# A change to a kernel

A Trainium2 kernel in Tile. Each change is traced through the code before it is run; then its result is given, and at the end why.

## The inputs

From the reference program:

~~~python
D_MODEL = 1024
BATCH = 1
SEQ = 512
DEPTH = 2
N_MIXERS = 3
N_MLA_LAYERS = (DEPTH + N_MIXERS - 1) // N_MIXERS
N_MLSTM_LAYERS = (DEPTH + N_MIXERS - 2) // N_MIXERS
N_RWKV_LAYERS = DEPTH // N_MIXERS
RMS_EPS = 1e-6
FFN_HIDDEN = 2816
MLA_HEADS = 8
MLA_Q_RANK = 512
MLA_KV_RANK = 256
MLA_NOPE = 128
MLA_ROPE = 64
MLA_V = 128
ROPE_THETA = 10000.0
Q_BLOCK = 128
MLSTM_HEADS = 8
MLSTM_QK = 64
MLSTM_V = 128
MLSTM_CONV = 4
MLSTM_CHUNK = 64
RWKV_HEAD = 64
RWKV_HEADS = D_MODEL // RWKV_HEAD
RWKV_DECAY_LORA = 64
RWKV_A_LORA = 64
RWKV_GATE_LORA = 128
RWKV_GN_EPS = 64e-5
kernel_name = 'hybrid_mla_mlstm_rwkv7_macaron'
F32 = jnp.float32
~~~

The reference program's inputs, by name, type and shape:

~~~text
x: float32 [1, 512, 1024]
positions: int32 [1, 512]
ffn_norm: float32 [2, 2, 1024]
ffn_w_gate: float32 [2, 2, 1024, 2816]
ffn_w_up: float32 [2, 2, 1024, 2816]
ffn_w_down: float32 [2, 2, 2816, 1024]
mix_norm: float32 [2, 1024]
final_norm: float32 [1024]
mla_w_a: float32 [1, 1024, 832]
mla_q_norm: float32 [1, 512]
mla_w_qb: float32 [1, 512, 1536]
mla_kv_norm: float32 [1, 256]
mla_w_kvb: float32 [1, 256, 2048]
mla_w_o: float32 [1, 1024, 1024]
ml_w_in: float32 [1, 1024, 3088]
ml_b_if: float32 [1, 16]
ml_conv_w: float32 [1, 4, 1024]
ml_conv_b: float32 [1, 1024]
ml_out_norm: float32 [1, 1024]
ml_w_o: float32 [1, 1024, 1024]
rw_mu: float32 [0, 6, 1024]
rw_w_r: float32 [0, 1024, 1024]
rw_w_k: float32 [0, 1024, 1024]
rw_w_v: float32 [0, 1024, 1024]
rw_w0: float32 [0, 1024]
rw_w1: float32 [0, 1024, 64]
rw_w2: float32 [0, 64, 1024]
rw_a0: float32 [0, 1024]
rw_a1: float32 [0, 1024, 64]
rw_a2: float32 [0, 64, 1024]
rw_g1: float32 [0, 1024, 128]
rw_g2: float32 [0, 128, 1024]
rw_k_k: float32 [0, 1024]
rw_k_a: float32 [0, 1024]
rw_r_k: float32 [0, 16, 64]
rw_ln_w: float32 [0, 1024]
rw_ln_b: float32 [0, 1024]
rw_w_o: float32 [0, 1024, 1024]
~~~

## The kernel

This version passes the check below. Parts that the changes do not touch are left out, as marked.

~~~python
from contextlib import ExitStack
import numpy as np
import concourse.bacc as bacc
import concourse.bass as bass
import concourse.tile as tile
from concourse import mybir
from concourse.bass_utils import run_bass_kernel_spmd
F32 = mybir.dt.float32
F32R = mybir.dt.float32r
BF16 = mybir.dt.bfloat16
I32 = mybir.dt.int32
AF = mybir.ActivationFunctionType
ALU = mybir.AluOpType
AX = mybir.AxisListType
P = 128
T = 512
D = 1024
ND = D // P
NT = T // P
NF = 22
H = 8
W = 1024
NU = NF // 2
NB = 2
ARENA = 28
LOADS = 2
AHEAD = 2
WARM = 36
EPS = 1e-6
V_FFN = 0
V_MIX = V_FFN + 4 * ND
V_FIN = V_MIX + 2 * ND
V_QN = V_FIN + ND
V_KVN = V_QN + 4
V_CONVW = V_KVN + 2
V_CONVB = V_CONVW + 4 * ND
V_BIF = V_CONVB + ND
V_ON = V_BIF + 1
V_END = V_ON + ND
class Trunk:
    def __init__(self, ctx, tc, t, out):
        self.tc, self.nc, self.t, self.out = tc, tc.nc, t, out
        self.const = ctx.enter_context(tc.tile_pool(name="const", bufs=1))
        self.wp = ctx.enter_context(tc.tile_pool(name="wp", bufs=3))
        self.tmp = ctx.enter_context(tc.tile_pool(name="tmp", bufs=8))
        self.small = ctx.enter_context(tc.tile_pool(name="small", bufs=2))
        self.ps = ctx.enter_context(tc.tile_pool(name="ps", bufs=6, space=bass.MemoryType.PSUM))
        self.ps2 = ctx.enter_context(tc.tile_pool(name="ps2", bufs=2, space=bass.MemoryType.PSUM))
        self.arena = ctx.enter_context(tc.tile_pool(name="arena", bufs=ARENA))
        self.x = [self.const.tile([P, T], F32, name=f"x{d}") for d in range(ND)]
        self.chunks, self.loads, self.loaded, self.split, self.made = [], [], [], [], {}
        self.first = 0
    def duo(self, name="pr", dt=F32R):
        return self.arena.tile([P, W], dt, name=name, tag="duo")
    def pair(self, name="pr"):
        d = self.duo(name)
        return d[:, :T], d[:, T:]
    def bank(self, name="mm"):
        return self.ps.tile([P, T], F32, name=name, tag="mm")
    def t512(self, name="t"):
        return self.tmp.tile([P, T], F32, name=name, tag="t")
    def load_later(self, name, step=W, pool=None, plus=None):
        self.loads.append((name, [(a, min(a + step, W)) for a in range(0, W, step)], pool, plus))
        return "load", len(self.loads) - 1
    def plan(self, name, n=W, src=None):
        if src is None:
            src = self.load_later(name)
            self.loads[-1] = name, [(0, n)], None, None
        self.chunks.append((name, n, src))
    def load_pieces(self):
        name, pieces, pool, plus = self.loads[len(self.loaded)]
        def row(name, *at):
            ap = self.t[name]
            for j in at:
                ap = ap[j]
            return ap
        ap = row(*name)
        raw = self.duo(pool, F32) if pool else self.wp.tile([P, W], F32, name="raw", tag="raw")
        self.loaded.append(raw)
        for a, b in pieces:
            self.nc.sync.dma_start(out=raw[:, a:b], in_=ap[:, a:b])
            yield
        if plus:
            self.nc.gpsimd.dma_start(out=raw, in_=row(*plus), accum_op=ALU.add)
    def load_to(self, n):
        while len(self.loaded) < min(n, len(self.loads)):
            list(self.load_pieces())
    def value(self, src):
        if src[0] == "load":
            self.first = max(self.first, src[1] + 1)
            self.load_to(self.first)
            return self.loaded[src[1]]
        if src[1] not in self.made:
            _, n, a, b, new = src
            a, b = self.value(a), self.value(b)
            t = self.duo("sum", F32) if new else b
            self.nc.vector.tensor_tensor(out=t, in0=a, in1=b, op=ALU.add)
            self.made[n] = t
        return self.made[src[1]]
    def split_pieces(self, pieces, ahead=True):
        _, n, src = self.chunks[len(self.split)]
        raw = self.value(src)
        hi = self.wp.tile([P, W], F32R, name="whi", tag="whi")
        lo = self.wp.tile([P, W], F32R, name="wlo", tag="wlo")
        self.split.append((hi, lo))
        for a, b in pieces or [(0, n)]:
            self.nc.scalar.copy(out=hi[:, a:b], in_=raw[:, a:b])
            self.nc.vector.tensor_tensor(out=lo[:, a:b], in0=raw[:, a:b], in1=hi[:, a:b].bitcast(F32),
                                         op=ALU.subtract)
            yield
        if ahead:
            self.load_to(self.first + LOADS)
    def split_next(self):
        if len(self.split) < len(self.chunks):
            list(self.split_pieces(None))
    def defer(self, n, step):
        self.later.append((self.used + n, step))
    def weights(self, *name):
        i = self.used
        assert self.chunks[i][0] == name, (self.chunks[i], name)
        self.used += 1
        for at in [x for x in self.later if x[0] <= self.used]:
            self.later.remove(at)
            at[1]()
        while len(self.split) <= min(i + AHEAD, len(self.chunks) - 1):
            self.split_next()
        hi, lo = self.split[i]
        return lambda c, n=P: (hi[:, c:c + n], lo[:, c:c + n])
    def mm3(self, out, lhs, rhs, start, stop):
        mm = self.nc.tensor.matmul
        mm(out, lhs[0], rhs[0], start=start, stop=False)
        mm(out, lhs[0], rhs[1], start=False, stop=False)
        mm(out, lhs[1], rhs[0], start=False, stop=stop)
    def mm3_(self, out, pairs, start, stop):
        for n, (a, b) in enumerate(pairs):
            self.nc.tensor.matmul(out, a, b, start=start and n == 0, stop=stop and n == len(pairs) - 1)
    def split_to(self, pr, src, scale=None):
        hi, lo = pr
        if scale is None:
            self.nc.scalar.copy(out=hi, in_=src)
            self.nc.vector.tensor_tensor(out=lo, in0=src, in1=hi.bitcast(F32), op=ALU.subtract)
        else:
            self.nc.scalar.activation(hi, src, AF.Identity, scale=scale)
            self.nc.vector.scalar_tensor_tensor(out=lo, in0=src, scalar=scale, in1=hi.bitcast(F32),
                                                op0=ALU.mult, op1=ALU.subtract)
    def project(self, w, bank):
        for k in range(ND):
            self.mm3(bank, w(k * P), self.xg[k], k == 0, k == ND - 1)
    def project2(self, w, bank):
        hi, lo = (a.rearrange("p (k m) -> p k m", k=ND)[:, :, 64:] for a in w(0, W))
        self.nc.scalar.copy(out=hi, in_=lo.bitcast(F32))
        for k in range(ND):
            for i in range(2):
                self.nc.tensor.matmul(bank, w(k * P)[0], self.xg[k][i], start=k + i == 0, stop=k + i == ND)
    def vec(self, c):
        return self.par[:, c:c + 1]
    def norm_begin(self, gcol):
        self.xg = [None] * ND
        self.gcol = gcol
        self.acc = self.small.tile([P, T], F32, name="acc", tag="acc", bufs=2)
        self.nacc = 0
    def norm_split(self, d):
        self.xg[d] = self.pair()
        self.split_to(self.xg[d], self.x[d], self.vec(self.gcol + d))
    def norm_square(self, d):
        self.square(self.acc, self.x[d], self.nacc == 0)
        self.nacc += 1
    def norm_tile(self, d):
        if self.gcol is not None:
            self.norm_split(d)
        self.norm_square(d)
    def square(self, acc, src, first):
        if first:
            self.nc.scalar.activation(acc, src, AF.Square)
        else:
            sq = self.t512("sq")
            self.nc.scalar.activation(sq, src, AF.Square)
            self.nc.vector.tensor_tensor(out=acc, in0=acc, in1=sq, op=ALU.add)
    def rstd(self, acc, n, times=None):
        st = self.ps2.tile([P, T], F32, name="st", tag="st")
        for q in range(NT):
            self.nc.tensor.matmul(st[:, q:q + 1], acc[:, q * P:(q + 1) * P], self.ones[:, 0:1], start=True, stop=True)
        ms = self.small.tile([P, NT], F32, name="ms", tag="ms")
# ... lines 184 to 188 left out
        r = self.small.tile([P, NT], F32, name="r", tag="r", bufs=6)
        self.nc.gpsimd.tensor_tensor(out=r, in0=ms, in1=self.mhalf[:, 0:NT], op=ALU.pow)
        return r
    def spread(self, r):
        hi = self.small.tile([P, NT], F32R, name="rh", tag="rh")
        lo = self.small.tile([P, NT], F32, name="rl", tag="rl")
        self.split_to((hi, lo), r)
        bc = self.ps2.tile([P, T], F32, name="bc", tag="st")
        for n, part in enumerate((hi.bitcast(F32), lo)):
            diag = self.tmp.tile([P, T], F32R, name="diag", tag="t")
# ... lines 199 to 204 left out
    def along(self, r, name="rb"):
        rb = self.small.tile([P, T], F32, name=name, tag="rb", bufs=2)
        self.nc.scalar.copy(out=rb, in_=self.spread(r))
        return rb
    def begin(self, gcol):
# ... lines 210 to 212 left out
        self.mhalf = self.const.tile([P, NT], F32, name="mhalf")
        nc.vector.memset(self.mhalf, -0.5)
        warm = self.small.tile([P, P], BF16, name="warm", tag="warm", bufs=1)
        nc.vector.memset(warm, 0.0)
        nc.scalar.copy(out=warm[:, 0:1], in_=warm[:, 1:2])
        idle = self.ps2.tile([P, T], F32, name="idle", tag="st")
        for i in range(WARM):
            nc.tensor.matmul(idle[:, 0:P], warm, warm, start=True, stop=True)
        self.par = self.const.tile([P, V_END], F32, name="par")
        nc.gpsimd.dma_start(out=self.par, in_=self.t["vecs"])
        cst = self.const.tile([P, self.t["cst"].shape[1]], F32, name="cst")
# ... lines 224 to 229 left out
        self.sign = cst[:, 4 * P + 1:4 * P + 2]
# ... lines 231 to 245 left out
    def constants(self):
        nc = self.nc
        self.onesr = self.const.tile([P, P], F32R, name="onesr")
        nc.scalar.copy(out=self.onesr, in_=self.ones)
        self.pick = self.const.tile([P, P + 40], F32R, name="pick")
        nc.gpsimd.memset(self.pick.bitcast(F32), 0.0)
        nc.gpsimd.memset(self.pick[:, 39:40].bitcast(F32), 1.0)
        self.selr = self.const.tile([P, 8], F32R, name="selr")
        nc.scalar.copy(out=self.selr, in_=self.sel)
        self.identb = self.const.tile([P, P], BF16, name="identb")
        nc.scalar.copy(out=self.identb, in_=self.ident)
        self.maskb = self.const.tile([P, P], BF16, name="maskb")
        nc.scalar.copy(out=self.maskb, in_=self.mask)
    def stats(self):
        while self.todo:
            self.norm_square(self.todo.pop(0))
        r = self.rstd(self.acc, D)
        return r, self.along(r)
    def normed_blocks(self, rb):
        nc = self.nc
        v = nc.vector
        ops = self.ops = {}
        def block(c, n):
            b = self.duo("xn", F32)
            for k in range(4):
                t = slice(n * 256, n * 256 + 256)
                v.scalar_tensor_tensor(out=b[:, k * 256:k * 256 + 256], in0=self.x[4 * c + k][:, t],
                                       scalar=self.vec(self.gcol_now + 4 * c + k), in1=rb[:, t],
                                       op0=ALU.mult, op1=ALU.mult)
            return b
        def split(p, b):
            ops[p] = self.duo(f"b{p}h"), self.duo(f"b{p}l")
            self.split_to(ops[p], b)
        b11 = block(0, 0)
        yield
        split(1, b11)
        yield
        b12 = block(0, 1)
        yield
        b22 = block(1, 1)
        yield
        t3 = self.duo("t3", F32)
        v.tensor_tensor(out=t3, in0=b22, in1=b12, op=ALU.subtract)
        v.tensor_tensor(out=b12, in0=b11, in1=b12, op=ALU.subtract)
        yield
        v.tensor_tensor(out=b11, in0=t3, in1=b11, op=ALU.add)
        split(6, b11)
        yield
        split(5, b12)
        yield
        split(7, t3)
        yield
        b21 = block(1, 0)
        yield
        split(2, b21)
        yield
        split(3, b22)
        yield
        v.tensor_tensor(out=b11, in0=b11, in1=b21, op=ALU.subtract)
        split(4, b11)
        yield
    def plain(self, f, j, half, xg, act):
        nc = self.nc
        g, u = self.bank("g"), self.bank("u")
        for k0 in range(0, ND, 4):
            w = self.weights("wgc", f, j, half, k0 // 4)
            for k in range(4):
                for b, o in ((g, 0), (u, P)):
                    self.mm3(b, w(k * 256 + o), xg[k0 + k], k0 + k == 0, k0 + k == ND - 1)
        if j + half == 0:
            if f == 0:
                self.constants()
            _, self.rb = self.stats()
            steps = self.normed_blocks(self.rb)
            for i in range(12):
                self.defer(1 + i // 2, lambda: next(steps))
        gr, ur = self.t512("gr"), self.t512("ur")
        nc.vector.tensor_tensor(out=gr, in0=g, in1=self.rb, op=ALU.mult)
        nc.vector.tensor_tensor(out=ur, in0=u, in1=self.rb, op=ALU.mult)
        nc.scalar.activation(gr, gr, AF.Silu)
        nc.vector.tensor_tensor(out=act, in0=gr, in1=ur, op=ALU.mult)
    def seven(self, act):
        nc = self.nc
        v = nc.vector
        HT = T // 2
        mm = nc.tensor.matmul
        def product(bank, p, first, last):
            w = self.weights("st", p)
            bh, bl = self.ops[p]
            for e in range(2):
                out = bank[:, e * HT:e * HT + HT]
                for k in range(4):
                    wh, wl = w(e * T + k * P)
                    b = slice(k * HT, k * HT + HT)
                    mm(out, wh, bh[:, b], start=first and e + k == 0, stop=False, skip_group_check=True)
                    mm(out, wh, bl[:, b], start=False, stop=False, skip_group_check=True)
                    mm(out, wl, bh[:, b], start=False, stop=last and e + k == 4, skip_group_check=True)
        def finish(c, dst):
            s = self.t512("sg")[:, :HT]
            nc.scalar.activation(s, c[:, :HT], AF.Silu)
            v.tensor_tensor(out=dst, in0=s, in1=c[:, HT:], op=ALU.mult)
        bx, by, bz, bw = (self.bank(n) for n in ("px", "py", "pz", "pw"))
        product(bx, 1, True, False)
        u2 = self.t512("u2")
        nc.scalar.copy(out=u2, in_=bx)
        product(by, 6, True, True)
        v.tensor_tensor(out=u2, in0=u2, in1=by, op=ALU.subtract)
        product(bz, 5, True, False)
        u4 = self.t512("u4")
        v.tensor_tensor(out=u4, in0=u2, in1=bz, op=ALU.add)
        product(bw, 7, True, False)
        v.scalar_tensor_tensor(out=u4, in0=bw, scalar=-1.0, in1=u4, op0=ALU.mult, op1=ALU.subtract)
        finish(u4, act[:, T + HT:])
        product(bx, 2, False, True)
        finish(bx, act[:, :HT])
        product(bz, 3, False, True)
        c12 = self.t512("c12")
        v.tensor_tensor(out=c12, in0=u2, in1=bz, op=ALU.add)
        finish(c12, act[:, HT:T])
        product(bw, 4, False, True)
        v.scalar_tensor_tensor(out=u2, in0=bw, scalar=-1.0, in1=u2, op0=ALU.mult, op1=ALU.subtract)
        finish(u2, act[:, T:T + HT])
    def ffn(self, f, next_gain):
        nc = self.nc
        xg = self.xg
        self.gcol_now = self.gcol
        acts, parts = [], []
        for j in range(NU):
            act = self.duo("act", F32)
            acts.append(act)
            if j < NB:
                for half in range(2):
                    self.plain(f, j, half, xg, act[:, half * T:half * T + T])
            else:
                self.seven(act)
        self.norm_begin(next_gain)
        def part(c):
            parts.append((self.duo("ah"), self.duo("al")))
            self.split_to(parts[c], acts[c])
        part(0)
        for h in range(2):
            banks = [self.bank(f"y{d}") for d in range(4)]
            ws = []
            if h and f == 0:
                steps = self.angles()
                for i in range(8):
                    self.defer(1 + i, lambda: next(steps))
            for c in range(NU):
                if h == 0 and c < NU - 1:
                    part(c + 1)
                ws.append(self.weights("wdn", f, h, c))
                a = [tuple(p[:, i * T:i * T + T] for p in parts[c]) for i in range(2)]
                if c < NU - 2:
                    for i in range(2):
                        for d in range(4):
                            self.mm3(banks[d], ws[-1](i * T + d * P), a[i], c + i == 0, False)
            for d in range(4):
                for i in range(4):
                    a = tuple(p[:, i % 2 * T:i % 2 * T + T] for p in parts[NU - 2 + i // 2])
                    self.mm3(banks[d], ws[-2 + i // 2](i % 2 * T + d * P), a, False, i == 3)
                x = self.x[4 * h + d]
                nc.vector.scalar_tensor_tensor(out=x, in0=banks[d], scalar=0.5, in1=x, op0=ALU.mult, op1=ALU.add)
                self.norm_tile(4 * h + d)
    def plan_ffn(self, f):
        for j in range(NB):
            for half in range(2):
                for k in range(2):
                    self.plan(("wgc", f, j, half, k))
        for j in range(NU - NB):
            a11, a21, a22, a12 = (("wgs", f, j, i) for i in range(4))
            s1 = self.load_later(a22, pool="sum", plus=a21)
            b11 = self.load_later(a11)
            s3 = self.load_later(a21, plus=a11)
            a11 = b11
            a12 = self.load_later(a12, pool="raw")
            a22 = self.load_later(a22)
            n = 2 * (f * NU + j)
            s2 = "sum", n, a11, s1, True
            s4 = "sum", n + 1, a12, s2, False
            for p, src in ((1, a11), (6, s2), (5, s1), (7, s3), (2, a12), (3, s4), (4, a22)):
                self.plan(("st", p), W, src)
        for h in range(2):
            for c in range(NU):
                self.plan(("wdn", f, h, c))
    def angles(self):
        nc = self.nc
        v = nc.vector
        pos = self.tmp.tile([P, T], I32, name="pos", tag="t")
        nc.gpsimd.dma_start(out=pos, in_=self.t["pos"].broadcast_to([P, T]))
        r = self.t512("r")
        v.tensor_scalar(r, pos, self.invf, None, ALU.mult)
        parts, rest = [], 2 * np.pi
        for _ in range(5):
            m, e = np.frexp(rest)
            c = float(np.ldexp(np.floor(np.ldexp(m, 12)), e - 12))
            parts.append(c)
            rest -= c
        big = 1.5 * 2.0 ** 23
        ns = []
        yield
        for bits in (20, 10, 0):
            n = self.t512("n")
            v.tensor_scalar(n, r, 0.5 / np.pi / 2.0 ** bits, big, ALU.mult, ALU.add)
            v.tensor_scalar(n, n, big, 2.0 ** bits, ALU.subtract, ALU.mult)
            for c in parts[:2]:
                v.scalar_tensor_tensor(out=r, in0=n, scalar=-c, in1=r, op0=ALU.mult, op1=ALU.add)
            ns.append(n)
            yield
        for c in parts[2:]:
            for n in ns:
                v.scalar_tensor_tensor(out=r, in0=n, scalar=-c, in1=r, op0=ALU.mult, op1=ALU.add)
            yield
        v.tensor_scalar(r, r, np.pi - 1e-6, -(np.pi - 1e-6), ALU.min, ALU.max)
        self.cos = self.small.tile([P, T], F32, name="cos", tag="hold", bufs=5)
        self.sin = self.small.tile([P, T], F32, name="sin", tag="hold", bufs=5)
        nc.scalar.activation(self.sin, r, AF.Sin, scale=self.sign)
        h = self.t512("h")
        nc.scalar.activation(h, r, AF.Sin, scale=0.5)
        v.tensor_tensor(out=h, in0=h, in1=h, op=ALU.mult)
        v.tensor_scalar(self.cos, h, -2.0, 1.0, ALU.mult, ALU.add)
        yield
    def rope(self, bank, cos, sin):
        nc = self.nc
        sw, t = self.t512("sw"), self.t512("t")
        for a in range(0, P, 32):
            b = a ^ 32
            nc.scalar.copy(out=sw[a:a + 32], in_=bank[b:b + 32])
        nc.vector.tensor_tensor(out=t, in0=bank, in1=cos, op=ALU.mult)
        nc.vector.tensor_tensor(out=sw, in0=sw, in1=sin, op=ALU.mult)
        nc.vector.tensor_tensor(out=t, in0=t, in1=sw, op=ALU.add)
        return t
    def halves(self, hi, lo, src):
        for (h, a), (l, _) in zip(hi, lo):
            self.nc.scalar.copy(out=h, in_=src[a])
            self.nc.vector.tensor_tensor(out=l, in0=src[a], in1=h.bitcast(F32), op=ALU.subtract)
    def scaled(self, pr, bank, by):
        t = self.t512("sc")
        self.nc.vector.tensor_tensor(out=t, in0=bank, in1=by, op=ALU.mult)
        self.split_to(pr, t)
    def mla(self, next_gain):
        nc = self.nc
        v = nc.vector
        xg = self.xg
        acc = [self.small.tile([P, T], F32, name=f"acc{i}", tag="acc", bufs=2) for i in range(2)]
        A, B = slice(0, 64), slice(64, P)
        def latent(i):
            b = self.bank("lat")
            self.project(self.weights("wa", i), b)
            return b
        def gained(b, a, col, first):
            f = self.t512("lat")
            nc.scalar.activation(f, b, AF.Identity, scale=self.vec(col))
            self.square(a, b, first)
            return f
        def normed(fs, by):
            prs = [self.pair() for _ in fs]
            for pr, f in zip(prs, fs):
                v.tensor_tensor(out=f, in0=f, in1=by, op=ALU.mult)
                self.split_to(pr, f)
            return prs
        def small(name):
            return self.small.tile([P, NT], F32, name=name, tag=name, bufs=1)
# ... lines 508 to 531 left out
        kns, qns, qrs, vs, outs = {}, {}, {}, {}, {}
        def project_k(p):
            chunk["kv"] = w = self.weights("wkv", p)
            for e in range(2):
                b = self.bank("kn")
                for k in range(2):
                    self.mm3(b, w(e * 256 + k * P), ckv[k], k == 0, k == 1)
                kns[2 * p + e] = self.pair()
                self.split_to(kns[2 * p + e], b)
# ... lines 541 to 553 left out
        def project_qn(p):
            w = self.weights("wqn", p)
            for e in range(2):
                b = self.bank("qn")
                for k in range(4):
                    self.mm3(b, w(e * T + k * P), cq[k], k == 0, k == 3)
                qns[2 * p + e] = self.pair()
                self.split_to(qns[2 * p + e], b)
        def project_qr(p):
            w = self.weights("wqr", p)
            b = self.bank("qr")
            for k in range(4):
                self.mm3(b, w(k * P), cq[k], k == 0, k == 3)
            qrs[p] = qr = self.pair()
            t = self.rope(b, self.cos, self.sin)
            self.halves([(qr[0][A], A), (qr[1][B], B)], [(qr[0][B], A), (qr[1][A], B)], t)
# ... lines 570 to 582 left out
        def scores(h):
# ... lines 584 to 586 left out
            for i in range(NT):
# ... lines 588 to 594 left out
                mx = self.small.tile([P, 3], F32, name="mx", tag="mx", bufs=6)
# ... lines 596 to 603 left out
        def turn(h):
            banks = [self.bank("pt"), self.bank("pt"), self.ps2.tile([P, T], F32, name="pt", tag="st")]
            for i in range(NT):
                for j in range(i + 1):
                    b, c = place[j]
                    c += (i - j) * P
                    nc.tensor.transpose(out=banks[b][:, c:c + P], in_=probs[h][i][:, j * P:(j + 1) * P],
                                        identity=self.ident)
            pts[h] = [self.pair() for _ in range(3)]
            for b, pr, n in zip(banks, pts[h], (512, 512, 256)):
                self.split_to((pr[0][:, :n], pr[1][:, :n]), b[:, :n])
        def mix(h):
            b = self.ps2.tile([P, T], F32, name="o", tag="st")
# ... lines 617 to 626 left out
            self.split_to(outs[h], b)
        def out(part, i):
            self.mix_out("wo", part, i, outs)
        fill = [[(project_v, 2)], [(project_qr, 2)], [(project_qn, 2)],
# ... lines 631 to 646 left out
    def plan_mla(self):
        for i in range(7):
            self.plan(("wa", i))
        def kv(p):
            self.plan(("wkv", p))
        def q(p):
            self.plan(("wqr", p), 512)
            self.plan(("wqn", p))
        kv(0), kv(1), kv(2), q(0), q(1), q(2), kv(3), q(3)
        for part in range(2):
            for i in range(4):
                self.plan(("wo", part, i))
    def mlstm(self, next_gain):
        nc = self.nc
        v, s = nc.vector, nc.scalar
        xg = self.xg
# ... lines 663 to 667 left out
        A, B = slice(0, 64), slice(64, P)
        def conv(i):
            b = self.bank("qk")
            self.project(self.weights("wqk", i), b)
            p, y = self.t512("p"), self.t512("conv")
            v.tensor_tensor(out=p, in0=b, in1=rb, op=ALU.mult)
            v.tensor_scalar(y, p, self.vec(V_CONVW + 3 * ND + i), self.vec(V_CONVB + i), ALU.mult, ALU.add)
            for j in range(1, 4):
                v.scalar_tensor_tensor(out=y[:, j:], in0=p[:, :T - j], scalar=self.vec(V_CONVW + (3 - j) * ND + i),
                                       in1=y[:, j:], op0=ALU.mult, op1=ALU.add)
            s.activation(y, y, AF.Silu)
            pr = self.pair()
            if i < 4:
                qz = self.pair("qz")
                for z, e, o in ((qz[0], A, B), (qz[1], B, A)):
                    nc.gpsimd.memset(z[o].bitcast(F32), 0.0)
                    s.copy(out=z[e], in_=y[e])
                s.copy(out=pr[0][B], in_=y[A])
                s.copy(out=pr[1][A], in_=y[B])
                v.tensor_tensor(out=pr[0][A], in0=y[A], in1=qz[0][A].bitcast(F32), op=ALU.subtract)
                v.tensor_tensor(out=pr[1][B], in0=y[B], in1=qz[1][B].bitcast(F32), op=ALU.subtract)
                pr = pr + qz
            else:
                self.halves([(pr[0][A], A), (pr[1][B], B)], [(pr[0][B], A), (pr[1][A], B)], y)
            qk[i] = pr
        vs = {}
        def values(half):
            banks = [self.bank("v") for _ in range(NT)]
            for c in range(4):
# ... lines 697 to 707 left out
        tiles = lambda a: a.rearrange("p (a b) -> p a b", a=NT)
        def turn(bank, c, src, row=0):
            n, m = src.shape
            nc.tensor.transpose(out=bank[0:m, c:c + n], in_=src, identity=self.ident[row:row + n, row:row + n])
        def small(name, n=32):
            return self.small.tile([P, n], F32, name=name, tag=name, bufs=1)
# ... lines 714 to 741 left out
        em = self.small.tile([P, T], F32, name="em", tag="rb", bufs=2)
# ... lines 743 to 764 left out
        ws, sums, nums, ys, sg, acc, which = {}, {}, {}, {}, {}, {}, {}
# ... lines 766 to 779 left out
        def spread(rows, h):
            b = self.ps2.tile([P, T], F32, name="spread", tag="st")
            nc.tensor.matmul(b, self.selr[:, h:h + 1].broadcast_to([P, P]), rows, start=True, stop=True)
            return b
        def decay(h):
            q, k = qk[h // 2], qk[4 + h // 2][h % 2]
            br = spread(rows, h)
            banks = [self.bank("s") for _ in range(3)]
            for i in range(NT):
                b, c = place[i]
                key = slice(i * P, (i + 1) * P)
                self.mm3_(banks[b][:, c:c + T - i * P],
                          [(k[:, key], q[2 + h % 2][:, i * P:]), (k[:, key], q[h % 2][:, i * P:])], True, True)
            dg = self.t512("dg")
            v.tensor_tensor(out=tiles(dg), in0=tiles(br), in1=self.maskT[:, None, :].broadcast_to([P, NT, P]),
                            op=ALU.add)
            dw = [self.t512("dw") for _ in range(3)]
            for i in range(NT):
                for j in range(i, NT):
                    b, c = place[i]
                    c += (j - i) * P
                    src = dg if i == j else br
                    w = which[i, j] + h
                    s.activation(dw[b][:, c:c + P], src[:, j * P:(j + 1) * P], AF.Exp, bias=cols[:, w:w + 1])
            ws[h] = []
            for b, n in zip(range(3), (512, 512, 256)):
                v.scalar_tensor_tensor(out=dw[b][:, :n], in0=banks[b][:, :n], scalar=0.125, in1=dw[b][:, :n],
                                       op0=ALU.mult, op1=ALU.mult)
                pr = self.pair()
                self.split_to((pr[0][:, :n], pr[1][:, :n]), dw[b][:, :n])
                ws[h].append(pr)
            for i in range(1, NT):
                b, c = place[i]
                n = T - i * P
                v.tensor_tensor(out=dw[0][:, i * P:], in0=dw[0][:, i * P:], in1=dw[b][:, c:c + n], op=ALU.add)
            sums[h] = self.pair()
            self.split_to(sums[h], dw[0])
        def gate(h):
            b = self.bank("og")
            self.project(self.weights("wog", h), b)
            sg[h] = self.small.tile([P, T], F32, name="sg", tag="hold", bufs=5)
            v.tensor_tensor(out=sg[h], in0=b, in1=rb, op=ALU.mult)
            s.activation(sg[h], sg[h], AF.Sigmoid)
            if h in nums:
                gain(h)
        def gain(h):
            v.scalar_tensor_tensor(out=sg[h], in0=sg[h], scalar=self.vec(V_ON + h), in1=nums.pop(h),
                                   op0=ALU.mult, op1=ALU.mult)
        def mix(h):
            num = self.bank("num")
            first, last = h % 4 == 0, h % 4 == 3
            if first:
                acc["rows"] = self.ps2.tile([P, T], F32, name="rows", tag="st")
# ... lines 833 to 848 left out
            def squares():
                self.mm3_(acc["rows"], [(row(32 + h), pr[0]), (row(32 + h), pr[1])], False, last)
            return squares
        def factors(half, squares):
            for f in squares:
                f()
# ... lines 855 to 860 left out
            v.scalar_tensor_tensor(out=a[g8], in0=sq[g8], scalar=1.0 / P, in1=n[g8],
                                   op0=ALU.mult, op1=ALU.add)
            yield
            ab = self.bank("ab")
            for j in range(NT):
                turn(ab, 8 * j, a[g8, j * P:(j + 1) * P])
            fc, fp = small("fc", 16), small("fp", 16)
            s.copy(out=tiles(fc), in_=tiles(ab[:, 0:32])[:, :, 4 * half:4 * half + 4])
            nc.gpsimd.tensor_tensor(out=fp, in0=fc, in1=self.mhalf[:, 0:1].broadcast_to([P, 16]), op=ALU.pow)
            yield
            fb = self.bank("fb")
            for j in range(NT):
                turn(fb, j * P, fp[:, 4 * j:4 * j + 4])
            self.split_to((frows[0:4], frows[32:36]), fb[0:4])
            yield
        def gated(h):
            v.tensor_tensor(out=sg[h], in0=spread(frows, h % 4), in1=sg[h], op=ALU.mult)
            ys[h] = self.pair()
            self.split_to(ys[h], sg[h])
        def out(part, i):
            self.mix_out("wo2", part, i, ys)
        def gates(p):
            gate(2 * p)
            gate(2 * p + 1)
        def decays(p):
            decay(2 * p)
            decay(2 * p + 1)
# ... lines 888 to 893 left out
        for p in range(3):
            a, b = 2 * p, 2 * p + 1
            conv(p + 5)
            gate(a + 2)
            pending = [mix(a), mix(b)]
            if p == 1:
                steps = factors(0, pending)
                for i in (1, 2, 4):
                    self.defer(i, lambda: next(steps))
                values(1)
                for i in range(4):
                    gated(i)
            if p != 2:
                gate(b + 2)
            if p != 1:
                for f in pending:
                    f()
            decay(a + 2)
            conv(p + 2) if p < 2 else out(0, 0)
            decay(b + 2)
        gate(7)
        pending = [mix(6), mix(7)]
        steps = factors(1, pending)
        for i in range(3):
            self.defer(1, lambda: next(steps))
            out(0, 1 + i)
        for i in range(4, 8):
            gated(i)
        self.norm_begin(next_gain)
        for i in range(4):
            out(1, i)
    def mix_out(self, name, part, i, src):
        w = self.weights(name, part, i)
        for j in range(2):
            b = self.bank("y")
            for k in range(4):
                self.mm3(b, w((j * 4 + k) * P), src[part * 4 + k], k == 0, k == 3)
            d = 2 * i + j
            self.nc.vector.tensor_tensor(out=self.x[d], in0=b, in1=self.x[d], op=ALU.add)
            if part:
                self.norm_tile(d)
    def plan_mlstm(self):
        self.plan(("wig",))
        def qk(i):
            self.plan(("wqk", i))
            self.plan(("wqk", 4 + i))
        def values(half):
            for c in range(4):
                self.plan(("wvm", half, c))
        def gates(*hs):
            for h in hs:
                self.plan(("wog", h))
        qk(0)
        values(0)
# ... lines 948 to 955 left out
        gates(6)
        self.plan(("wo2", 0, 0))
        gates(7)
        for i in range(1, 8):
            self.plan(("wo2", i // 4, i % 4))
    def finish(self):
        nc = self.nc
        rb = self.spread(self.rstd(self.acc, D))
        for d in range(ND):
            o = self.t512("o")
            nc.vector.scalar_tensor_tensor(out=o, in0=self.x[d], scalar=self.vec(V_FIN + d), in1=rb,
                                           op0=ALU.mult, op1=ALU.mult)
            nc.sync.dma_start(out=self.out[d * P:(d + 1) * P, :], in_=o)
    def run(self, phases):
        gains = {"f0": V_FFN, "f1": V_FFN + ND, "f2": V_FFN + 2 * ND, "f3": V_FFN + 3 * ND,
                 "a": V_MIX, "m": V_MIX + ND, "end": None}
        for p in phases:
            if p[0] == "f":
                self.plan_ffn(int(p[1]))
            elif p == "a":
                self.plan_mla()
            else:
                self.plan_mlstm()
        self.begin(gains[phases[0]])
        if phases[0] != "f0":
            self.constants()
            list(self.angles())
        for p, q in zip(phases, phases[1:] + ["end"]):
            if p[0] == "f":
                self.ffn(int(p[1]), gains[q])
            elif p == "a":
                self.mla(gains[q])
            else:
                self.mlstm(gains[q])
        self.finish()
INV_FREQ = [
    1, 0.749894202, 0.562341332, 0.421696514,
# ... lines 993 to 1000 left out
def layout(i):
    i = {k: np.asarray(v) for k, v in i.items()}
    c = np.ascontiguousarray
    a = {"xT": c(i["x"][0].T), "pos": c(i["positions"])}
    gu = np.stack([i["ffn_w_gate"].reshape(4, D, NF, P), i["ffn_w_up"].reshape(4, D, NF, P)])
    pairs = gu.reshape(2, 4, 2, 4, P, 2, NU, P)
    a["wgc"] = c(pairs[:, :, :, :, :, :, :NB].transpose(1, 6, 5, 2, 4, 3, 0, 7)).reshape(4, NB, 2, 2, P, W)
    blocks = pairs[..., NB:, :].transpose(1, 6, 5, 2, 4, 0, 3, 7)
    blocks = blocks.reshape(4, NU - NB, 4, P, W)
    a["wgs"] = c(blocks[:, :, [0, 2, 3, 1]])
    dn = i["ffn_w_down"].reshape(4, 2, NU, P, 2, T)
    a["wdn"] = c(dn.transpose(0, 4, 2, 3, 1, 5)).reshape(4, 2, NU, P, W)
    def tiles(w):
        ki, m = w.shape[0] // P, w.shape[1] // P
        return w.reshape(ki, P, m, P).transpose(2, 1, 0, 3).reshape(m, P, ki * P)
    wa = i["mla_w_a"][0]
    q, kv, pe = wa[:, :512], wa[:, 512:768], wa[:, 768:]
    a["wa"] = c(tiles(np.concatenate([kv, pe, pe, q], 1)))
    wkv = i["mla_w_kvb"][0].reshape(2, P, 4, 2, 2, P)
    a["wkv"] = c(np.concatenate([wkv[:, :, :, :, 0].transpose(2, 1, 3, 0, 4).reshape(4, P, 512),
                                 wkv[:, :, :, :, 1].transpose(2, 1, 0, 3, 4).reshape(4, P, 512)], 2))
    wq = i["mla_w_qb"][0].reshape(4, P, 4, 2, 192)
    a["wqn"] = c(wq[..., :P].transpose(2, 1, 3, 0, 4)).reshape(4, P, W)
    a["wqr"] = c(wq[..., P:].transpose(2, 1, 0, 3, 4)).reshape(4, P, 512)
    def wout(w):
        return c(w.reshape(2, 4, P, 4, 2, P).transpose(0, 3, 2, 4, 1, 5)).reshape(2, 4, P, W)
    a["wo"] = wout(i["mla_w_o"][0])
    a["wo2"] = wout(i["ml_w_o"][0])
# ... lines 1029 to 1033 left out
    a["wqk"] = c(tiles(wi[:, :1024]))
    a["wvm"] = c(wi[:, 1024:2048].reshape(4, 2, P, 2, T).transpose(3, 0, 2, 1, 4)).reshape(2, 4, P, W)
    a["wog"] = c(tiles(wi[:, 2048:3072]))
    def cols(v):
        return v.reshape(-1, P).T
    bif = np.zeros((P, 1), np.float32)
    bif[0:8, 0], bif[32:40, 0] = i["ml_b_if"][0, :8], i["ml_b_if"][0, 8:]
# ... lines 1041 to 1046 left out
    invf = np.tile(np.array(INV_FREQ, np.float32), 4)[:, None]
    sign = np.tile(np.repeat(np.array([-1, 1], np.float32), 32), 2)[:, None]
    sel = np.concatenate([np.eye(32, 8), np.eye(96, 8)]).astype(np.float32)
    a["cst"] = c(np.concatenate([ident, ones, later, later.T, invf, sign, sel], 1))
    return a
PHASES = ["f0", "a", "f1", "f2", "m", "f3"]
def build(arrays, phases=PHASES):
    nc = bacc.Bacc("TRN2", target_bir_lowering=False, num_devices=1)
    t = {n: nc.dram_tensor("in_" + n, v.shape, mybir.dt.from_np(v.dtype), kind="ExternalInput").ap()
         for n, v in arrays.items()}
    out = nc.dram_tensor("outT", (D, T), F32, kind="ExternalOutput").ap()
    with tile.TileContext(nc) as tc, ExitStack() as ctx:
        Trunk(ctx, tc, t, out).run(phases)
    return nc
def kernel(**inputs):
    arrays = layout(inputs)
    nc = build(arrays)
    r = run_bass_kernel_spmd(nc, [{"in_" + n: v for n, v in arrays.items()}], core_ids=[0])
    return np.ascontiguousarray(np.asarray(r.results[0]["outT"]).T).reshape(1, T, D)
~~~

## The check

Each version is built for the chip and then run in the instruction-level simulator with its race detector on. The run must end, and the outputs must be finite and agree with the reference within bounds. A version can fail by a data race, a semaphore race, a deadlock, NaN or inf, wrong values, a read of memory that it has not written, or a refusal by the build. The simulator fills memory that was never written with NaN and refuses most reads of bytes that still belong to an earlier tile. Tile gives a tile its slot at its first write; tiles of one tag take their slots in the order in which the code first writes them, while other ready work may be reordered; a deadlock over slots is found when the kernel is built.

## Change 1, to the kernel above

~~~diff
--- before.py
+++ after.py
@@ -22,8 +22,9 @@
 W = 1024
 NU = NF // 2
 NB = 2
+DC = 3
 ARENA = 28
-LOADS = 2
+LOADS = 3
 AHEAD = 2
 WARM = 36
 EPS = 1e-6
@@ -47,7 +48,8 @@
         self.ps = ctx.enter_context(tc.tile_pool(name="ps", bufs=6, space=bass.MemoryType.PSUM))
         self.ps2 = ctx.enter_context(tc.tile_pool(name="ps2", bufs=2, space=bass.MemoryType.PSUM))
         self.arena = ctx.enter_context(tc.tile_pool(name="arena", bufs=ARENA))
-        self.x = [self.const.tile([P, T], F32, name=f"x{d}") for d in range(ND)]
+        self.xx = [self.const.tile([P, 2, T], F32, name=f"xx{d}") for d in range(ND // 2)]
+        self.x = [self.xx[d // 2][:, d % 2] for d in range(ND)]
         self.chunks, self.loads, self.loaded, self.split, self.made = [], [], [], [], {}
         self.first = 0
     def duo(self, name="pr", dt=F32R):
@@ -67,23 +69,29 @@
             src = self.load_later(name)
             self.loads[-1] = name, [(0, n)], None, None
         self.chunks.append((name, n, src))
+    def row(self, name, *at):
+        ap = self.t[name]
+        for j in at:
+            ap = ap[j]
+        return ap
     def load_pieces(self):
         name, pieces, pool, plus = self.loads[len(self.loaded)]
-        def row(name, *at):
-            ap = self.t[name]
-            for j in at:
-                ap = ap[j]
-            return ap
-        ap = row(*name)
+        ap = self.row(*name)
         raw = self.duo(pool, F32) if pool else self.wp.tile([P, W], F32, name="raw", tag="raw")
         self.loaded.append(raw)
         for a, b in pieces:
             self.nc.sync.dma_start(out=raw[:, a:b], in_=ap[:, a:b])
             yield
         if plus:
-            self.nc.gpsimd.dma_start(out=raw, in_=row(*plus), accum_op=ALU.add)
+            self.nc.gpsimd.dma_start(out=raw, in_=self.row(*plus), accum_op=ALU.add)
     def load_to(self, n):
         while len(self.loaded) < min(n, len(self.loads)):
+            list(self.load_pieces())
+    def load_ahead(self):
+        while len(self.loaded) < min(self.first + LOADS, len(self.loads)):
+            if self.loads[len(self.loaded)][2] is None:
+                if sum(at[2] is None for at in self.loads[self.first:len(self.loaded)]) == 2:
+                    break
             list(self.load_pieces())
     def value(self, src):
         if src[0] == "load":
@@ -91,7 +99,7 @@
             self.load_to(self.first)
             return self.loaded[src[1]]
         if src[1] not in self.made:
-            _, n, a, b, new = src
+            _, n, a, b, new = src[:5]
             a, b = self.value(a), self.value(b)
             t = self.duo("sum", F32) if new else b
             self.nc.vector.tensor_tensor(out=t, in0=a, in1=b, op=ALU.add)
@@ -108,8 +116,10 @@
             self.nc.vector.tensor_tensor(out=lo[:, a:b], in0=raw[:, a:b], in1=hi[:, a:b].bitcast(F32),
                                          op=ALU.subtract)
             yield
+        if src[0] == "sum" and len(src) == 6:
+            self.nc.gpsimd.dma_start(out=raw, in_=self.row(*src[5]), accum_op=ALU.add)
         if ahead:
-            self.load_to(self.first + LOADS)
+            self.load_ahead()
     def split_next(self):
         if len(self.split) < len(self.chunks):
             list(self.split_pieces(None))
@@ -304,7 +314,7 @@
         v.tensor_tensor(out=b11, in0=b11, in1=b21, op=ALU.subtract)
         split(4, b11)
         yield
-    def plain(self, f, j, half, xg, act):
+    def plain(self, f, j, half, xg, outs):
         nc = self.nc
         g, u = self.bank("g"), self.bank("u")
         for k0 in range(0, ND, 4):
@@ -323,8 +333,8 @@
         nc.vector.tensor_tensor(out=gr, in0=g, in1=self.rb, op=ALU.mult)
         nc.vector.tensor_tensor(out=ur, in0=u, in1=self.rb, op=ALU.mult)
         nc.scalar.activation(gr, gr, AF.Silu)
-        nc.vector.tensor_tensor(out=act, in0=gr, in1=ur, op=ALU.mult)
-    def seven(self, act):
+        nc.vector.tensor_tensor(out=outs, in0=gr, in1=ur, op=ALU.mult)
+    def seven(self, outs):
         nc = self.nc
         v = nc.vector
         HT = T // 2
@@ -355,57 +365,160 @@
         v.tensor_tensor(out=u4, in0=u2, in1=bz, op=ALU.add)
         product(bw, 7, True, False)
         v.scalar_tensor_tensor(out=u4, in0=bw, scalar=-1.0, in1=u4, op0=ALU.mult, op1=ALU.subtract)
-        finish(u4, act[:, T + HT:])
+        finish(u4, outs[3])
         product(bx, 2, False, True)
-        finish(bx, act[:, :HT])
+        finish(bx, outs[0])
         product(bz, 3, False, True)
         c12 = self.t512("c12")
         v.tensor_tensor(out=c12, in0=u2, in1=bz, op=ALU.add)
-        finish(c12, act[:, HT:T])
+        finish(c12, outs[1])
         product(bw, 4, False, True)
         v.scalar_tensor_tensor(out=u2, in0=bw, scalar=-1.0, in1=u2, op0=ALU.mult, op1=ALU.subtract)
-        finish(u2, act[:, T:T + HT])
+        finish(u2, outs[2])
     def ffn(self, f, next_gain):
-        nc = self.nc
+        v = self.nc.vector
         xg = self.xg
         self.gcol_now = self.gcol
-        acts, parts = [], []
+        acts, slabs = [], []
         for j in range(NU):
-            act = self.duo("act", F32)
-            acts.append(act)
+            g, i = divmod(j - DC, 4)
+            if j < DC:
+                acts.append(self.duo("act", F32))
+                outs = [acts[j][:, i * 256:i * 256 + 256] for i in range(4)]
+            else:
+                if i == 0:
+                    slabs.append([self.duo("slab", F32) for _ in range(4)])
+                outs = [a[:, i * 256:i * 256 + 256] for a in slabs[g]]
             if j < NB:
                 for half in range(2):
-                    self.plain(f, j, half, xg, act[:, half * T:half * T + T])
+                    self.plain(f, j, half, xg, acts[j][:, half * T:half * T + T])
             else:
-                self.seven(act)
+                self.seven(outs)
+            if i == 3 and j > DC:
+                b11, b12, _, b22 = slabs[g]
+                v.tensor_tensor(out=b12, in0=b22, in1=b12, op=ALU.subtract)
+                v.tensor_tensor(out=b12, in0=b12, in1=b11, op=ALU.add)
         self.norm_begin(next_gain)
-        def part(c):
+        self.down_plain(f, acts, self.operands(slabs))
+        self.down_seven(slabs)
+    def down_plain(self, f, acts, steps):
+        parts = []
+        for act in acts:
             parts.append((self.duo("ah"), self.duo("al")))
-            self.split_to(parts[c], acts[c])
-        part(0)
+            self.split_to(parts[-1], act)
+        for i in range(20):
+            self.defer(1 + i if i < 6 else 2 * i - 3, lambda: next(steps, None))
+        if f == 0:
+            angles = self.angles()
+            for i in range(8):
+                self.defer(2 + 2 * i, lambda: next(angles))
         for h in range(2):
             banks = [self.bank(f"y{d}") for d in range(4)]
             ws = []
-            if h and f == 0:
-                steps = self.angles()
-                for i in range(8):
-                    self.defer(1 + i, lambda: next(steps))
-            for c in range(NU):
-                if h == 0 and c < NU - 1:
-                    part(c + 1)
+            for c in range(DC):
                 ws.append(self.weights("wdn", f, h, c))
                 a = [tuple(p[:, i * T:i * T + T] for p in parts[c]) for i in range(2)]
-                if c < NU - 2:
+                if c < DC - 1:
                     for i in range(2):
                         for d in range(4):
                             self.mm3(banks[d], ws[-1](i * T + d * P), a[i], c + i == 0, False)
             for d in range(4):
-                for i in range(4):
-                    a = tuple(p[:, i % 2 * T:i % 2 * T + T] for p in parts[NU - 2 + i // 2])
-                    self.mm3(banks[d], ws[-2 + i // 2](i % 2 * T + d * P), a, False, i == 3)
+                for i in range(2):
+                    self.mm3(banks[d], ws[-1](i * T + d * P), a[i], False, i == 1)
                 x = self.x[4 * h + d]
-                nc.vector.scalar_tensor_tensor(out=x, in0=banks[d], scalar=0.5, in1=x, op0=ALU.mult, op1=ALU.add)
-                self.norm_tile(4 * h + d)
+                v = self.nc.vector
+                v.scalar_tensor_tensor(out=x, in0=banks[d], scalar=0.5, in1=x, op0=ALU.mult, op1=ALU.add)
+    def operands(self, slabs):
+        v = self.nc.vector
+        self.ops = {}
+        def split(p, g, b):
+            self.ops[p, g] = self.duo(f"b{p}h"), self.duo(f"b{p}l")
+            self.split_to(self.ops[p, g], b)
+        def less(g, b):
+            v.tensor_tensor(out=b, in0=slabs[g][1], in1=b, op=ALU.subtract)
+        for g in range(2):
+            b11, t2, b21, b22 = slabs[g]
+            split(1, g, b11)
+            yield
+            split(6, g, t2)
+            yield
+            split(3, g, b22)
+            less(g, b22)
+            yield
+            split(5, g, b22)
+            yield
+        for g in range(2):
+            b11, t2, b21, b22 = slabs[g]
+            less(g, b11)
+            split(7, g, b11)
+            yield
+            split(2, g, b21)
+            yield
+        for g in range(2):
+            less(g, slabs[g][2])
+            split(4, g, slabs[g][2])
+            yield
+    def down_seven(self, slabs):
+        nc = self.nc
+        v = nc.vector
+        HT = T // 2
+        mm = nc.tensor.matmul
+        def product(banks, p, c, first=True, last=True):
+            w = self.weights("dn", p)
+            bh, bl = self.ops[p, c // 2]
+            for j in range(2):
+                k = (c % 2 * 2 + j) * HT
+                bh_, bl_ = bh[:, k:k + HT], bl[:, k:k + HT]
+                begin, end = first and c + j == 0, last and c == 3 and j == 1
+                for m in range(4):
+                    out = banks[m // 2][:, m % 2 * HT:m % 2 * HT + HT]
+                    wh, wl = w(j * T + m * P)
+                    mm(out, wh, bh_, start=begin and m % 2 == 0, stop=False, skip_group_check=True)
+                    mm(out, wh, bl_, start=False, stop=False, skip_group_check=True)
+                    mm(out, wl, bh_, start=False, stop=end and m % 2 == 1, skip_group_check=True)
+        two = lambda a: a.rearrange("p (a b) -> p a b", a=2)
+        def add(half, n, src, sign):
+            for b in range(2):
+                x = self.xx[2 * half + b][:, :, n * HT:n * HT + HT]
+                v.scalar_tensor_tensor(out=x, in0=two(src[b]), scalar=sign, in1=x, op0=ALU.mult, op1=ALU.add)
+        def banks(name):
+            return [self.bank(name) for _ in range(2)]
+        bx, by, bz = banks("dx"), banks("dy"), banks("dz")
+        bv = [self.ps2.tile([P, T], F32, name="dv", tag="st") for _ in range(2)]
+        for c in range(5):
+            if c < 4:
+                product(bx, 1, c)
+                product(by, 6, c)
+                product(bz, 5, c)
+            if c:
+                product(bv, 3, c - 1)
+        xs = [self.t512("xs") for _ in range(2)]
+        for b in range(2):
+            nc.scalar.activation(xs[b], bx[b], AF.Identity, scale=0.5)
+        u2 = [self.t512("u2") for _ in range(2)]
+        for b in range(2):
+            v.scalar_tensor_tensor(out=u2[b], in0=by[b], scalar=-0.5, in1=xs[b], op0=ALU.mult, op1=ALU.add)
+        u4 = [self.t512("u4") for _ in range(2)]
+        for b in range(2):
+            v.scalar_tensor_tensor(out=u4[b], in0=bz[b], scalar=0.5, in1=u2[b], op0=ALU.mult, op1=ALU.add)
+        add(0, 1, bv, 0.5)
+        add(0, 1, u4, 1.0)
+        add(0, 0, xs, 1.0)
+        add(1, 1, u4, -1.0)
+        add(1, 0, u2, -1.0)
+        bw, bx = banks("dw"), banks("dx")
+        for c in range(4):
+            product(bw, 7, c, last=False)
+            product(bx, 2, c)
+        add(1, 1, bw, -0.5)
+        add(0, 0, bx, 0.5)
+        for d in range(4):
+            self.norm_tile(d)
+        for c in range(4):
+            product(bw, 4, c, first=False)
+        add(1, 0, bw, -0.5)
+        for d in range(4, 8):
+            self.norm_tile(d)
     def plan_ffn(self, f):
         for j in range(NB):
             for half in range(2):
@@ -425,8 +538,25 @@
             for p, src in ((1, a11), (6, s2), (5, s1), (7, s3), (2, a12), (3, s4), (4, a22)):
                 self.plan(("st", p), W, src)
         for h in range(2):
-            for c in range(NU):
+            for c in range(DC):
                 self.plan(("wdn", f, h, c))
+        sums = []
+        for c in range(5):
+            if c < 4:
+                a11, a21, a22, a12 = (("wds", f, i, c) for i in range(4))
+                s1 = self.load_later(a22, pool="sum", plus=a21)
+                a11 = self.load_later(a11)
+                sums.append(("sum", ("dn", f, c), a11, s1, True, a12))
+                for p, src in ((1, a11), (6, sums[c]), (5, s1)):
+                    self.plan(("dn", p), W, src)
+            if c:
+                self.plan(("dn", 3), W, ("sum", ("dn", f, c - 1)))
+        for c in range(4):
+            a11, a21, a22, a12 = (("wds", f, i, c) for i in range(4))
+            self.plan(("dn", 7), W, self.load_later(a21, pool="sum", plus=a11))
+            self.plan(("dn", 2), W, self.load_later(a12))
+        for c in range(4):
+            self.plan(("dn", 4), W, self.load_later(("wds", f, 2, c)))
     def angles(self):
         nc = self.nc
         v = nc.vector
@@ -905,10 +1035,13 @@
                     gated(i)
             if p != 2:
                 gate(b + 2)
-            if p != 1:
+            if p == 0:
                 for f in pending:
                     f()
             decay(a + 2)
+            if p == 2:
+                for f in pending:
+                    f()
             conv(p + 2) if p < 2 else out(0, 0)
             decay(b + 2)
         gate(7)
@@ -1009,7 +1142,9 @@
     blocks = blocks.reshape(4, NU - NB, 4, P, W)
     a["wgs"] = c(blocks[:, :, [0, 2, 3, 1]])
     dn = i["ffn_w_down"].reshape(4, 2, NU, P, 2, T)
-    a["wdn"] = c(dn.transpose(0, 4, 2, 3, 1, 5)).reshape(4, 2, NU, P, W)
+    a["wdn"] = c(dn[:, :, :DC].transpose(0, 4, 2, 3, 1, 5)).reshape(4, 2, DC, P, W)
+    blocks = dn[:, :, DC:].reshape(4, 2, 4, 2, P, 2, T).transpose(0, 5, 1, 2, 4, 3, 6).reshape(4, 4, 4, P, W)
+    a["wds"] = c(blocks[:, [0, 2, 3, 1]])
     def tiles(w):
         ki, m = w.shape[0] // P, w.shape[1] // P
         return w.reshape(ki, P, m, P).transpose(2, 1, 0, 3).reshape(m, P, ki * P)
~~~

### Trace

1. Hunks in order.
   - Constants: `DC = 3`, `LOADS` 2→3.
   - `self.xx`: four [P,2,T] const tiles. `self.x[d]` becomes a view.
   - `row` becomes a method. `load_ahead` stops after two unread `wp` loads.
   - `value` takes `src[:5]`. `split_pieces` adds an accumulating DMA of `src[5]` into a sum.
   - `plain` and `seven` take `outs`.
   - `ffn` has 3 acts and 8 slabs, tag "duo".
   - New `down_plain`, `operands` and `down_seven`, using `ps` 6 and `ps2` 2 banks.
   - `plan_ffn` gains "dn" chunks.
   - mlstm delays the squares at p == 2.
   - `layout` shortens `wdn` and adds `wds`.

2. Do the views of x keep their meaning? `self.xx[d // 2][:, d % 2]` is [P,T] at the same total bytes (4×4 KiB = 8×2 KiB). `add` takes `self.xx[2 * half + b][:, :, n * HT:...]`, so bank b, column half m%2, is tile 4·half+2b+m%2. The product writes `banks[m // 2][:, m % 2 * HT:...]`, so the indices agree. `begin` fills x in lines left out; it sees an AP of the old shape.

3. Layout. `dn` is [f, k, j, P, m, T]. After the transpose it is [f, m, k, c, P, jj, T], flattened to m·2+k, and `[0, 2, 3, 1]` gives a11, a21, a22, a12, the names used in the plan. Chunk c covers j = 3+2c and 4+2c. The slab column is `(c % 2 * 2 + j) * HT` of slab c//2. For j=3, `divmod(0,4)` is (0,0); for j=10 it is (1,3). For j=2 it is (-1,3), but `j > DC` is false, so no slab is touched. `outs` 0..3 receive b11, b12, b21, b22, matching the old column ranges.

4. Is the algebra right? t2 = b22−b12+b11. `less` yields b11−b12 for product 5, b22−b12 for 7, t2−b21 for 4.
   - c12 = M1−M6+M5+M3, with s4 = a12+a11+a21+a22: a11·b12 + a12·b22.
   - c22 = −u4−M7 = a21·b12 + a22·b22.
   - c21 = −u2−M7−M4 = a21·b11 + a22·b21.
   - c11 = M1+M2.

   The 0.5 factors are in `xs`, −0.5, 0.5 and the `add` signs. `split(3, g, b22)` precedes `less(g, b22)`, and product 2 splits b21 before it is altered. The values hold.

5. Weight order. The plan gives 1,6,5 per c with 3 for c−1 after c≥1, then 7,2 four times, then 4 four times; `product` calls run the same way, so the assert holds. Chunk 3's source has length 2 and its key is already in `made`, so the unpack is not reached. Only chunk 6 has length 6: its DMA adds a12 after both splits have read the tile, and the later split reads it. Tile orders those tracked accesses, and an accumulating DMA belongs on gpsimd, as coded.

6. Are operands made in time? Steps 0–5 fire at weight calls 1–6, then step i at 2i−3: step 6 at 9, 7 at 11, 13 at 23. Products start at call 7. (5,1) is step 7, first needed at call 16. (3,1) is step 6, needed at 21. (7,0) is step 8 at call 13, needed at 23. (4,1) is at 23, needed at 33. Later `next(steps, None)` calls do nothing. Eight angle steps match eight yields and end at call 16, before `xs` at call 22; `xs`, `u2`, `u4` need six of eight "t" slots.

7. Arena in seven, 28 slots. At j=7..10: 14 operand duos, 3 acts, 8 slabs = 25. Weight duos: after chunk 7 `load_ahead` reaches base+6, so the next s1 joins a12 and s2. The old s1 was last read in split 5. That is three, total 28. At the next chunk 1, s1 and a12 are live, and s2 comes at chunk 6: again three. It fits exactly.

8. Arena in the plain half, where the load is earlier. At call 8, before split 3: xg 8, acts 2, operands 10, b11/b22/b21, s1 and a12 = 25, then 27. Split 4: b21 has gone and b22 too, so 25+2 = 27. The sum s2 then follows b11's release: 27. No overflow.

9. Arena in the down phase. Slabs 8 plus parts 6 = 14 at call 1. Step by step: 16, 18, s1(c0) 19, 21; call 4 gives 23, less b22 of g0, plus s1(c1) = 23; parts 0 go, 21. Call 5: 23, with s1(c2) 24, then 22. Call 6: 24, sum 25, then 23. Call 9: (3,1) 25, sum1 26. Later releases outpace the additions. Peak 26. The final xg pairs arrive when few operands remain.

10. `wp` raw, three slots. At chunk 1, b11 is still needed by s2 while s3 and a22 load: three. The guard `== 2` stops a fourth. For dn, one a11 is ahead of one in use.

11. PSUM. bx, by, bz take six "mm" banks and bv both "st" banks; the y banks release at their x updates. In a product `begin and m % 2 == 0` starts only the left half of each bank; the right half's first matmul finds cleared bits and overwrites, per the Trainium skill's `first_mm` zero-region rule. The read of bw before product 4 is mid-group, which that PSUM page allows when synchronised. Product 4 has `first=False`, so it accumulates onto M7. Later bw and bx need four of six banks, freed by `xs` and the u2/u4 reads.

12. Are norms taken too early? Tiles 0–3 follow all four `add(0, ...)` calls and both M2 adds; 4–7 follow the last `add(1, 0, bw, -0.5)`. `norm_begin` resets `xg`, `gcol`, `acc` and `nacc`, and `gcol_now` and `xg` are captured earlier.

13. mlstm. Squares for heads 4 and 5 now follow `decay(6)`. `rows` was already held until head 7, and `spread` takes the other "st" slot as in `decay(7)`. Two `pr` tiles live longer. Visible duos near decay(6): xg 8, qk 3, ys 4, decay 4, plus values; `mix` and `values` are partly left out, so the exact sum cannot be formed, but there appears room. The matmuls remain in head order 4, 5, 6, 7.

14. Weighing: the tightest access is the next s1 load at j=7..10, which meets exactly 28 slots and is closed by the old s1's last read in split 5. The unseen lines of `mix` and `begin` leave some doubt. No fault follows from the printed lines; the forecast is a pass.

Verdict before the run: it passes the check (chance of passing: 81 in 100).

### Result

The version passed the check. It also gave the right result on a Trainium2 chip.

## Why change 1 passed

A near version deadlocked:

~~~text
DeadlockException: Deadlock detected!
Tile sum_2213 (needed by I-2214, InstTensorTensor from kernel.py::105) is waiting for a slot of tag 'duo' of pool 'arena' (bufs=28); all of that tag's slots are held by act_189, act_407, act_584, b1h_324, b1l_325, b2h_502, b2l_503, b3h_539, b3l_540, b4h_544, b4l_545, b5h_448, b5l_449, b6h_414, b6l_415, b7h_452, b7l_453, raw_2146, slab_1771, slab_1772, slab_1773, slab_1774, slab_821, slab_822, slab_823, slab_824, sum_1945, sum_2181.
[cut]
~~~

From that version to this one:

~~~diff
--- before.py
+++ after.py
@@ -25,5 +25,5 @@
 DC = 3
 ARENA = 28
-LOADS = 4
+LOADS = 3
 AHEAD = 2
 WARM = 36
~~~

The near version ran out of slots of tag "duo" of the arena while the last `seven` units run. There 14 operand tiles, 3 acts and 8 slabs hold 25 of 28 slots, which leaves three for weight tiles: the sums and a12.

For one unit the loads are s1, a11, s3, a12, a22, numbered from base. Splitting chunk 1 reads a11, so `self.first` becomes base+2. With `LOADS = 3`, `load_ahead` stops below base+5, before the next unit's s1. Chunk 6 then creates s2 beside s1 and a12: 28. The next s1 is first written only after chunk 7 moves `first` to base+3, when the old s1 has been read by split 5.

With 4, the bound after chunk 1 is base+6. The guard counts only loads whose pool is None, so the next s1 goes ahead. The message lists 25 plus `raw_2146`, `sum_1945` and `sum_2181`, and the `InstTensorTensor` wants `sum_2213`: a 29th tile. By the order of loads and sums in the code these are a12, s1, the next s1 and s2. The listed holders wait for later chunks, which come after s2. The slot count comes from the message, the bound from the code: a sum must get its slot before tiles of the next unit take it.

The trace in hindsight. The forecast was right. Step 7 decided it, with three weight duos on top of 25. Its range is too wide, and step 14 repeats it: "the next s1 load at j=7..10" meeting 28 is false. Chunk 7 of j=7 is split before the second four slabs are written, and after j=10 the next load is the first `wdn`, which goes to `wp`. The next s1 load meets 28 at j=8 and 9 only; s2 also brings j=10 to 28. Steps 8 and 9 recount correctly, at 27 and 26. Step 10 credits the wrong line: at chunk 1 the bound base+5 ends the loads, and the guard `== 2` acts only on runs of `wp` loads such as `wgc` and `wdn`. Step 13 rested on left-out lines and "there appears room"; the pass settles that, and the doubt over `mix` and `begin`.

To carry over. When a prefetch depth changes in a kernel whose early loads share a slot tag with sums made later, recount the tag at the moment each sum is first written, including loads that the prefetch guard does not count.
